# A change to a kernel

A Trainium2 kernel in Tile. Each change is traced through the code before it is run; then its result is given, and at the end why.

## The inputs

From the reference program:

~~~python
D_MODEL = 1024
BATCH = 1
SEQ = 256
DEPTH = 2
N_META = 16
HG_HEADS = 8
HG_DK = 128
HG_DV = D_MODEL // HG_HEADS
HG_DIM_K = HG_HEADS * HG_DK
HG_DIM_V = HG_HEADS * HG_DV
CHUNK = 16
PAD_FRONT = (-N_META) % CHUNK
CONV_DIM = D_MODEL
CONV_WIDTH = 31
D_FF = 2816
N_EXPERTS = 8
TOP_K = 2
D_FF_EXPERT = 3584
N_DENSE = (DEPTH + 1) // 2
N_MOE = DEPTH // 2
DN_ALPHA = (2 * DEPTH) ** 0.25
DN_BETA = (8 * DEPTH) ** -0.25
LN_EPS = 1e-5
RMS_EPS = 1e-6
OFF_Q = 0
OFF_F = OFF_Q + HG_DIM_K
OFF_I = OFF_F + HG_DIM_K
OFF_OG = OFF_I + HG_DIM_V
OFF_CV = OFF_OG + HG_DIM_V
OFF_CG = OFF_CV + CONV_DIM
OFF_GA = OFF_CG + CONV_DIM
OFF_GB = OFF_GA + D_MODEL
IN_COLS = OFF_GB + D_MODEL
kernel_name = "hgrn2_conformer_gated_moe_deepnorm"
~~~

The reference program's inputs, by name, type and shape:

~~~text
x: float32 [1, 256, 1024]
meta_tokens: float32 [16, 1024]
ln_in_g: float32 [1024]
ln_in_b: float32 [1024]
w_in: float32 [2, 1024, 8192]
lower_bounds: float32 [2, 1024]
hg_norm_g: float32 [2, 1024]
w_hg_out: float32 [2, 1024, 1024]
conv_w: float32 [2, 31, 1024]
conv_b: float32 [2, 1024]
conv_ln_g: float32 [2, 1024]
conv_ln_b: float32 [2, 1024]
w_conv_out: float32 [2, 1024, 1024]
w_out: float32 [2, 1024, 1024]
ln1_g: float32 [2, 1024]
ln1_b: float32 [2, 1024]
ffn_w_gate: float32 [1, 1024, 2816]
ffn_w_up: float32 [1, 1024, 2816]
ffn_w_down: float32 [1, 2816, 1024]
moe_router: float32 [1, 1024, 8]
moe_w_gate: float32 [1, 8, 1024, 3584]
moe_w_up: float32 [1, 8, 1024, 3584]
moe_w_down: float32 [1, 8, 3584, 1024]
ln2_g: float32 [2, 1024]
ln2_b: float32 [2, 1024]
~~~

## The kernel

This version passes the check below. Parts that the changes do not touch are left out, as marked.

~~~python
from contextlib import ExitStack
import concourse.bass as bass
import concourse.tile as tile
from concourse import mybir
from concourse.masks import make_identity
F32 = mybir.dt.float32
F32R = mybir.dt.float32r
I32 = mybir.dt.int32
U8 = mybir.dt.uint8
AF = mybir.ActivationFunctionType
ALU = mybir.AluOpType
AX = mybir.AxisListType
PSUM = bass.MemoryType.PSUM
P = 128
D = 1024
KB = D // P
NM = 16
S = 256
T = NM + S
# ... lines 20 to 23 left out
NE = 8
FFE = 3584
# ... lines 26 to 29 left out
CW = 256
CAP = 128
VECS = ["ln_in_g", "ln_in_b", "lower_bounds", "hg_norm_g", "conv_b", "conv_ln_g", "conv_ln_b",
        "ln1_g", "ln1_b", "ln2_g", "ln2_b"]
def f32(ap):
    return ap.bitcast(F32)
# ... lines 36 to 58 left out
    def activation(self, out, in_, func, **k):
        need = self.SETS.get(func)
        if need and need != self.now:
            self.eng.preload_act_table_set(need)
            self.now = need
        return self.eng.activation(out, in_, func, **k)
class Trunk:
    def __init__(self, ctx, tc, I, out, dbg=None):
        self.ctx, self.tc, self.nc, self.I, self.out = ctx, tc, tc.nc, I, out
        self.dbg = dbg or {}
        pool = lambda name, bufs, **k: ctx.enter_context(tc.tile_pool(name=name, bufs=bufs, **k))
# ... lines 70 to 72 left out
        self.hs = pool("halves", 17)
        self.tp = pool("temps", 6)
        self.sp = pool("small", 2)
        self.dp = tc.tile_pool(name="mixer", bufs=1)
        self.mp = None
        self.ps = pool("psum", 3, space=PSUM)
# ... lines 79 to 81 left out
        self.stream, self.fill, self.pend = [], [], []
        self.t_pe = self.t_dve = 0.0
        self.V = Priced(self.nc.vector, self)
        self.A = Tables(self.nc.scalar)
    def name(self, s="t"):
        self.n += 1
        return f"{s}{self.n}"
    def half(self, n, dt=F32, nm="hs", k=4):
        return self.hs.tile([P, k, n], dt, tag="hs", name=self.name(nm))
    def wide(self, n):
        return self.hs.tile([P, 4, n], F32, tag="wide", name=self.name("wide"), bufs=2)
    def halves(self, n, dt=F32, nm="hs"):
        return Halves([self.half(n, dt, nm), self.half(n, dt, nm)])
    def tmp(self, shape, dt=F32):
        return self.tp.tile(shape, dt, tag="tmp", name=self.name("tmp"))
    def mm(self, shape=(P, 512)):
        return self.ps.tile(list(shape), F32, tag="mm", name=self.name("mm"))
    def ca(self, shape=(P, 512)):
        return self.pc.tile(list(shape), F32, tag="ca", name=self.name("ca"))
    def st(self, shape=(P, 512)):
        return self.pst.tile(list(shape), F32, tag="st", name=self.name("st"))
    def pump(self):
        if self.stream:
            try:
                next(self.stream[0])
            except StopIteration:
                self.stream.pop(0)
        self.t_dve = max(self.t_dve, self.t_pe - 6.0)
        while self.fill and self.t_dve < self.t_pe:
            try:
                next(self.fill[0])
            except StopIteration:
                self.fill.pop(0)
    def drain(self, fill=True):
        while self.stream:
            try:
                next(self.stream[0])
            except StopIteration:
                self.stream.pop(0)
        while fill and self.fill:
            try:
                next(self.fill[0])
            except StopIteration:
                self.fill.pop(0)
    def flush(self):
        pend, self.pend = self.pend, []
        for f in pend:
            f()
# ... lines 130 to 132 left out
    def dumph(self, name, hv, n, lo=None):
        if name in self.dbg:
            for i in range(2):
# ... lines 136 to 138 left out
                if lo is not None:
                    self.nc.vector.tensor_tensor(t, a, f32(lo.t[i]), op=ALU.add)
# ... lines 141 to 143 left out
    def split(self, hi, lo, src, eng=None):
        self.A.activation(hi, src, AF.Copy)
        (eng or self.V).tensor_tensor(lo, src, f32(hi), op=ALU.subtract)
    def plan(self):
        I = self.I
# ... lines 149 to 151 left out
        def layer(l):
            wi = I["w_in"][l]
            mat = {n: (wi, i * D) for i, n in enumerate(["Q", "F", "I", "OG", "CV", "CG", "GA", "GB"])}
            mat["CO"], mat["HO"], mat["WO"] = [(I[n][l], 0) for n in ("w_conv_out", "w_hg_out", "w_out")]
            for n, j in self.order:
                w, c = mat[n]
                u.append(cols(w, c + j * CW))
# ... lines 159 to 163 left out
        for j in range(FF // CW):
            u.append(cols(I["ffn_w_gate"][0], j * CW))
            u.append(cols(I["ffn_w_up"][0], j * CW))
        wd = I["ffn_w_down"][0]
        for c in range(4):
            for a, b in ((0, 8), (8, 16), (16, 22)):
                u.append(wd[a * P:b * P, c * CW:(c + 1) * CW].rearrange("(k p) n -> p k n", p=P))
# ... lines 171 to 175 left out
    def load_ahead(self, upto):
        while len(self.loaded) < min(upto, len(self.units)):
            src = self.units[len(self.loaded)]
            t = self.rawp.tile([P, 2048], F32, tag="raw", name=self.name("raw"))
            k, n = src.shape[1], src.shape[2]
            v = t[:, :k * n].rearrange("p (k n) -> p k n", k=k)
            self.nc.sync.dma_start(v, src)
            self.loaded.append((t, k, n))
    def prep(self, upto):
        while len(self.ready) < min(upto, len(self.units)):
# ... lines 186 to 193 left out
            self.ready.append([a[:, :m].rearrange("p (k n) -> p k n", k=k) for a in (hi, lo)])
# ... lines 195 to 202 left out
    def gemm(self, x, lo, n, evac, psums=None, start=True, stop=True, kmap=None, kouter=False):
# ... lines 204 to 207 left out
        ps = psums or [self.mm((P, n)) for _ in range(2)]
        its = [(i, c) for i in range(k) for c in range(2)] if kouter else [(i, c) for c in range(2) for i in range(k)]
        for j, (i, c) in enumerate(its):
            xh, xl = x[0].blk(kmap[i], lo, lo + n), x[1].blk(kmap[i], lo, lo + n)
            a = slice(c * P, (c + 1) * P)
            first, last = start and i == 0, stop and i == k - 1
            nc.tensor.matmul(ps[c], whi[:, i, a], xh, start=first, stop=False)
            nc.tensor.matmul(ps[c], whi[:, i, a], xl, start=False, stop=False)
            nc.tensor.matmul(ps[c], wlo[:, i, a], xh, start=False, stop=last)
            self.t_pe += 3 * n * 0.000427
            if j == k - 1:
                self.flush()
# ... lines 220 to 222 left out
        if evac:
            self.pend.append(lambda: evac(ps))
        return ps
    def consts(self):
        nc, cp, I = self.nc, self.cp, self.I
        self.ident = cp.tile([P, P], F32, name="ident")
        make_identity(nc, self.ident)
        self.ones = cp.tile([P, P], F32, name="ones")
        nc.vector.memset(self.ones, 1.0 / D)
# ... lines 232 to 236 left out
    def level_masks(self):
        nc, cp = self.nc, self.cp
        self.masks = {}
        for h in (0, 1, 2, 4, 8, 16, 32, 64):
            f = self.tmp([P, P])
            if h == 0:
                nc.vector.tensor_copy(f, self.ident)
# ... lines 244 to 255 left out
    def params(self):
        nc, cp, I = self.nc, self.cp, self.I
        rows = self.tmp([P, P])
# ... lines 259 to 273 left out
        pt = self.st()
        nc.tensor.transpose(pt[:, :P], rows, self.ident)
        self.cols = cp.tile([P, P], F32, name="cols")
        nc.vector.tensor_copy(self.cols, pt[:, :P])
        self.cw = []
        for l in range(2):
            a = I["conv_w"][l].rearrange("j (b p) -> (j b) p", p=P)
            t0, t1 = self.tmp([P, P]), self.tmp([P, P])
            nc.scalar.dma_start(t0, a[0:P])
            nc.scalar.dma_start(t1[:120], a[P:248])
            pt = self.st()
            nc.tensor.transpose(pt[:, 0:P], t0, self.ident)
            nc.tensor.transpose(pt[:, P:248], t1[:120], self.ident[:120, :120])
            c = cp.tile([P, TAPS, KB], F32, name=f"cw{l}")
            nc.vector.tensor_copy(c.rearrange("p j b -> p (j b)"), pt[:, :248])
            self.cw.append(c)
    def col(self, nm, b, l=0):
        i = self.colix[nm] + l * KB + b
        return self.cols[:, i:i + 1]
    def lower_bound(self):
# ... lines 294 to 303 left out
        v.tensor_tensor(s, e0, e1, op=ALU.add)
        v.reciprocal(s, s)
        v.tensor_tensor(p0, e0, s, op=ALU.mult)
        v.tensor_tensor(e1, e1, s, op=ALU.mult)
        v.tensor_tensor(lb, p0, e1, op=ALU.add)
# ... lines 309 to 311 left out
        v.tensor_tensor(z, lb, has, op=ALU.mult)
        v.tensor_scalar(m, has, -1.0, 1.0, op0=ALU.mult, op1=ALU.add)
        v.tensor_tensor(z, z, m, op=ALU.add)
        self.A.activation(z, z, AF.Ln)
        v.tensor_scalar(m, m, -1e30, None, op0=ALU.mult)
        v.tensor_tensor(c[:, 0, :], z, m, op=ALU.add)
        v.tensor_scalar(c[:, 1, :], lb, -1.0, 1.0, op0=ALU.mult, op1=ALU.add)
# ... lines 319 to 325 left out
    def tok_stats(self, t, k):
        nc = self.nc
        st = self.sp.tile([P, 2, 6], F32, tag="bst", name=self.name("bst"))
        for c in range(2):
            nc.vector.bn_stats(st[:k, c, :], t[:k, c * 512:(c + 1) * 512])
        mv = self.sp.tile([P, 2], F32, tag="bmv", name=self.name("bmv"))
        nc.vector.bn_aggr(mv[:k], st[:k].rearrange("p c s -> p (c s)"))
        return mv, self.rstd_col(mv, k)
    def load_tokens(self):
        nc, I = self.nc, self.I
        x, m = I["x"][0], I["meta_tokens"]
        self.xt = []
        for i, (a, k) in enumerate(((0, 128), (128, 128), (256, 16))):
            t = self.hs.tile([P, D], F32, tag="hs", name=self.name("xt"))
# ... lines 340 to 344 left out
            self.xt.append((t, a, k))
    def input_norm(self):
        nc = self.nc
        for t, a, k in self.xt:
            mv, r = self.tok_stats(t, k)
            nc.vector.tensor_scalar(t[:k], t[:k], mv[:k, 0:1], r[:k], op0=ALU.subtract, op1=ALU.mult)
        hi, lo = self.halves(T, F32R, "h_hi"), self.halves(T, F32R, "h_lo")
        for b in range(KB):
            pt = self.mm((P, T))
            for t, a, k in self.xt:
                nc.tensor.transpose(pt[:, a:a + k], t[:k, b * P:(b + 1) * P], self.ident[:k, :k])
            f = self.tmp([P, T])
            nc.vector.tensor_scalar(f, pt, self.col("ln_in_g", b), self.col("ln_in_b", b),
                                    op0=ALU.mult, op1=ALU.add)
            self.split(hi.blk(b), lo.blk(b), f)
        return hi, lo
    def norm_sums(self, s, r, first, eng=None):
        nc = self.nc
        s1, s2 = s
        if first:
            self.A.activation(s1, r, AF.Copy)
            self.A.activation(s2, r, AF.Square)
        else:
            q = self.tmp(list(r.shape))
            self.A.activation(q, r, AF.Square)
            eng = eng or self.V
            eng.tensor_tensor(s1, s1, r, op=ALU.add)
            eng.tensor_tensor(s2, s2, q, op=ALU.add)
    def new_sums(self, n):
        t = self.tp.tile([P, 2, n], F32, tag="sums", name=self.name("sums"), bufs=1)
        return t[:, 0, :], t[:, 1, :]
    def norm_stats(self, s, n):
        nc = self.nc
        mu, e2 = self.st((P, n)), self.st((P, n))
        nc.tensor.matmul(mu, self.ones, s[0], start=True, stop=True)
        nc.tensor.matmul(e2, self.ones, s[1], start=True, stop=True)
        v = self.tmp([P, n])
# ... lines 382 to 384 left out
        rs = self.tp.tile([P, n], F32, tag="rstd", name=self.name("rstd"), bufs=1)
        self.A.activation(v, v, AF.Ln, bias=self.eps[:, 0:1])
        self.A.activation(rs, v, AF.Exp, scale=-0.5)
        return mu, rs
    def normed(self, r, mu, rs):
        t = self.tmp(list(r.shape))
        self.V.tensor_tensor(t, r, mu, op=ALU.subtract)
        self.V.tensor_tensor(t, t, rs, op=ALU.mult)
        return t
    def post_norm(self, r, s, g, b):
# ... lines 395 to 397 left out
        for i in range(KB):
            t = self.normed(r.blk(i), mu, rs)
            f = self.tmp([P, T])
# ... lines 401 to 403 left out
    def residual(self, r, h, ps, i, s):
        t = self.tmp([P, T])
        self.V.scalar_tensor_tensor(t, f32(h[1].blk(i)), ALPHA, ps, op0=ALU.mult, op1=ALU.add)
        self.V.scalar_tensor_tensor(r.blk(i), f32(h[0].blk(i)), ALPHA, t, op0=ALU.mult, op1=ALU.add)
        self.norm_sums(s, r.blk(i), i == 0)
    def conv(self, l, u, ready, s, t0, n, out):
        nc = self.nc
        cw = self.cw[l]
        for j in range(4):
# ... lines 413 to 415 left out
            acc = [self.st((P, n)) for _ in range(2)]
            for tap in range(TAPS):
                for c in range(2):
                    b = 2 * j + c
                    src = u.blk(b, t0 + tap, t0 + tap + n)
                    w = cw[:, tap, b:b + 1]
                    if tap == 0:
                        self.V.tensor_scalar(acc[c], src, w, self.col("conv_b", b, l), op0=ALU.mult, op1=ALU.add)
                    else:
                        self.V.scalar_tensor_tensor(acc[c], src, w, acc[c], op0=ALU.mult, op1=ALU.add)
                yield
            for c in range(2):
                b = 2 * j + c
                y = u.blk(b, 0, n)
                self.A.activation(y, acc[c], AF.Copy)
# ... lines 431 to 435 left out
        for b in range(KB):
            t = self.normed(u.blk(b, 0, n), mu, rs)
            f = self.tmp([P, n])
# ... lines 439 to 441 left out
    def forget(self, l, ps, j, c, k):
        nc, V = self.nc, self.V
        e = self.tmp([P, 2, T])
        z = self.tmp([P, 2, T])
        for i in range(2):
            self.A.activation(e[:, i, :], ps[i], AF.Abs)
        self.A.activation(e, e, AF.Exp, scale=-1.0)
        self.A.activation(e, e, AF.Ln, bias=1.0)
        b0 = 2 * j % 4
        cc, kk = c[:, b0:b0 + 2, :], k[:, b0:b0 + 2, :]
        w = None
        if l == 1:
            w = self.tmp([P, 2, T])
# ... lines 455 to 459 left out
        self.A.activation(kk, z, AF.Exp)
        if l == 0:
            return
        e = self.tmp([P, 2, T])
        self.A.activation(e, w, AF.Abs)
        self.A.activation(e, e, AF.Exp, scale=-1.0)
        self.A.activation(e, e, AF.Ln, bias=1.0)
        for i in range(2):
            b = 2 * j + i
            V.tensor_scalar(kk[:, i, :], kk[:, i, :], self.omlb[:, b:b + 1], None, op0=ALU.mult)
        V.scalar_tensor_tensor(w, w, 0.0, e, op0=ALU.max, op1=ALU.add)
        V.tensor_tensor(cc, cc, w, op=ALU.add)
    def values(self, ps, j):
        nc = self.nc
        for i in range(2):
            self.A.activation(self.itmp[i][:, :T], ps[i], AF.Copy)
        def turn():
            for i in range(2):
                pt = self.ca()
                for a in range(3):
                    nc.tensor.transpose(pt[:, a * P:(a + 1) * P], self.itmp[i][:, a * P:(a + 1) * P], self.ident)
                self.A.activation(self.v[:, :, 2 * j + i, :], pt[:, :384].rearrange("p (a v) -> p a v", a=3), AF.Copy)
        self.pend.append(turn)
    def attention(self, hf, c, k, q):
# ... lines 484 to 486 left out
        kq = [self.half(T, nm="kq") for _ in range(2)]
        banks = {}
        def mm_level(lev, ks, qs, tail):
            b = banks[lev] = []
            for blk in range(2):
                p = self.ca((P, 4, P))
# ... lines 493 to 495 left out
                b.append(p)
            self.t_pe += 1.8
            if tail:
                p = self.ca((P, 4, NM))
                for i in range(4):
                    nc.tensor.matmul(p[:NM, i, :], ks[:, i, S:T], qs[:, i, S:T], start=True, stop=True)
                b.append(p)
                self.t_pe += 0.35
        def keep(lev, h):
            b = banks.pop(lev)
            m = self.masks[h]
            for p, dst in zip(b, (a0[:, :, 0:P], a1[:, :, 0:P])):
                V.copy_predicated(dst, m[:, None, :].to_broadcast([P, 4, P]), p)
            if len(b) == 3:
                V.copy_predicated(a2, m[:NM, None, :NM].to_broadcast([NM, 4, NM]), b[2][:NM])
        def level(lev, h):
# ... lines 512 to 519 left out
            (cl, cr), (kl, _), (_, qr), (tl, tr) = parts(c), parts(k), parts(q), parts(t)
            last = (cl[:, :, h - 1:h] if h <= 8 else cl[:, :, :, h - 1:h]).to_broadcast(list(cl.shape))
            def one():
                if h > 1:
                    V.tensor_tensor(tl, last, cl, op=ALU.subtract)
# ... lines 525 to 527 left out
                else:
                    self.A.activation(tl, kl, AF.Copy)
            def two():
                V.tensor_tensor(cr, cr, last, op=ALU.add)
                V.tensor_tensor(tr, tr, qr, op=ALU.mult)
                if h > 1:
                    V.tensor_tensor(tl, tl, kl, op=ALU.mult)
            return one, two, lambda: mm_level(lev, t, t, h <= 8), lambda: keep(lev, h)
        def join_128(lev):
            t = kq[lev % 2]
            last = c[:, :, P - 1:P].to_broadcast([P, 4, P])
            def one():
                V.tensor_tensor(t[:, :, :P], last, c[:, :, :P], op=ALU.subtract)
                self.A.activation(t[:, :, P:T], c[:, :, P:T], AF.Exp)
                self.A.activation(t[:, :, :P], t[:, :, :P], AF.Exp)
            def two():
                V.tensor_tensor(c[:, :, P:S], c[:, :, P:S], last, op=ALU.add)
                V.tensor_tensor(t[:, :, P:T], t[:, :, P:T], q[:, :, P:T], op=ALU.mult)
                V.tensor_tensor(t[:, :, :P], t[:, :, :P], k[:, :, :P], op=ALU.mult)
            def three():
                p = self.ca((P, 4, P))
# ... lines 549 to 551 left out
                banks[lev] = p
            return one, two, three, lambda: self.A.activation(a0[:, :, P:2 * P], banks.pop(lev), AF.Copy)
        def join_256(lev):
            t, tq = kq[lev % 2], kq[1 - lev % 2]
            last = c[:, :, S - 1:S].to_broadcast([P, 4, S])
            def one():
                V.tensor_tensor(t[:, :, :S], last, c[:, :, :S], op=ALU.subtract)
                self.A.activation(t[:, :, :S], t[:, :, :S], AF.Exp)
            def two():
                V.tensor_tensor(t[:, :, :S], t[:, :, :S], k[:, :, :S], op=ALU.mult)
            def three():
                p = self.ca((P, 2, 4, NM))
# ... lines 564 to 568 left out
                banks[lev] = p
            def four():
                p = banks.pop(lev)
                V.tensor_copy(a0[:, :, S:T], p[:, 0])
                V.tensor_copy(a1[:, :, P:P + NM], p[:, 1])
            return one, two, three, four
        none = lambda: None
        steps = [(none, none, lambda: mm_level(-1, k, q, True), lambda: keep(-1, 0))]
        steps += [level(i, h) for i, h in enumerate((1, 2, 4, 8, 16, 32, 64))]
# ... lines 578 to 590 left out
    def heads(self, sog, o, t0, n):
        nc, V = self.nc, self.V
        prev = None
        for hd in range(NH + 1):
            if prev:
                ph, pp, sq = prev
                ms = self.ca((P, n))
                nc.tensor.matmul(ms, self.ones_h, sq, start=True, stop=True)
            cur = None
            if hd < NH:
                p = self.ca((P, T))
# ... lines 602 to 606 left out
            if prev:
                rs = self.tmp([P, n])
                self.A.activation(rs, ms, AF.Ln, bias=self.eps[:, 1:2])
                self.A.activation(rs, rs, AF.Exp, scale=-0.5)
                f = self.tmp([P, n])
                V.tensor_tensor(f, pp[:, t0:T], rs, op=ALU.mult)
                V.tensor_tensor(f, f, sog.blk(ph), op=ALU.mult)
                self.split(o[0].blk(ph), o[1].blk(ph), f)
            prev = None
            if cur:
                sq = self.tmp([P, n])
# ... lines 618 to 620 left out
    def mixer(self, l, h):
# ... lines 622 to 625 left out
        u = Halves([self.wide(T + PADL) for _ in range(2)])
# ... lines 627 to 629 left out
        self.fill.append(self.conv(l, u, ready, self.new_sums(n), t0, n, yc))
        c = Halves([None, None])
        k, q = Halves([None, None]), Halves([None, None])
        sg = {}
        def gate(ps, j):
            sg[j] = self.tmp([P, 2, T])
            for i in range(2):
                self.A.activation(sg[j][:, i, :], ps[i], AF.Sigmoid)
        def value(ps, j):
            for i in range(2):
                V.tensor_tensor(u.blk(2 * j + i, PADL, T + PADL), ps[i], sg[j][:, i, :], op=ALU.mult)
            ready.add(j)
        def copy_out(dst, fn=None):
            def f(ps, j):
                for i in range(2):
                    self.A.activation(dst.blk(2 * j + i), ps[i], AF.Copy)
# ... lines 646 to 653 left out
        def qfi(hf):
# ... lines 655 to 662 left out
            if hf == 0:
                self.flush()
                for nm, x in (("c", c), ("k", k), ("q", q)):
                    self.dumph(f"{nm}{l}", Halves([x.t[0], x.t[0]]), T)
            self.pend.append(lambda: self.stream.append(self.attention(hf, c.t[hf], k.t[hf], q.t[hf])))
# ... lines 668 to 673 left out
        def gained(hf):
            self.A.activation(sog.t[hf], sog.t[hf], AF.Silu)
            for b in range(4 * hf, 4 * hf + 4):
                self.A.activation(sog.blk(b), sog.blk(b), AF.Copy, scale=self.col("hg_norm_g", b, l))
# ... lines 678 to 685 left out
        while self.fill:
            try:
                next(self.fill[0])
            except StopIteration:
                self.fill.pop(0)
        self.dumph(f"yc{l}", yc[0], n, yc[1])
        o = self.halves(n, F32R, "o_hi"), self.halves(n, F32R, "o_lo")
        self.stream.append(self.heads(sog, o, t0, n))
        def conv_out(ps, j):
            for i in range(2):
                b = 2 * j + i
                V.tensor_tensor(m.blk(b), m.blk(b), ps[i], op=ALU.mult)
        for j in range(4):
            self.gemm(yc, 0, n, lambda ps, j=j: conv_out(ps, j))
        self.flush()
# ... lines 701 to 703 left out
        def merge(ps, j):
            for i in range(2):
                b = 2 * j + i
                f = self.tmp([P, n])
                V.tensor_tensor(f, ga.blk(b), ps[i], op=ALU.mult)
                V.tensor_tensor(f, f, m.blk(b), op=ALU.add)
                self.split(mx[0].blk(b), mx[1].blk(b), f)
        for j in range(4):
            self.gemm(o, 0, n, lambda ps, j=j: merge(ps, j))
        self.flush()
        self.dumph(f"mx{l}", mx[0], n, mx[1])
        return mx
    def out_proj0(self, h, mx):
        r, s = Halves([self.wide(T) for _ in range(2)]), self.new_sums(T)
        def evac(ps, j):
            for i in range(2):
                self.residual(r, h, ps[i], 2 * j + i, s)
        for j in range(4):
            self.gemm(mx, 0, T, lambda ps, j=j: evac(ps, j), kouter=j == 0)
        self.flush()
        return self.post_norm(r, s, "ln1_g", "ln1_b")
    def ffn(self, h):
        nc, V = self.nc, self.V
        nb = FF // P
        gh = [self.half(T, F32R, "f_hi") for _ in range((nb + 3) // 4)]
        gl = [self.half(T, F32R, "f_lo") for _ in range((nb + 3) // 4)]
        hid = Halves(gh), Halves(gl)
        gs = {}
        def gate(ps, j):
            gs[j] = self.tmp([P, 2, T])
            for i in range(2):
                self.A.activation(gs[j][:, i, :], ps[i], AF.Silu)
        def up(ps, j):
            f = self.tmp([P, 2, T])
            for i in range(2):
                b = 2 * j + i
                V.tensor_tensor(f[:, i, :], gs[j][:, i, :], ps[i], op=ALU.mult)
                self.split(hid[0].blk(b), hid[1].blk(b), f[:, i, :])
        for j in range(FF // CW):
            self.gemm(h, 0, T, lambda ps, j=j: gate(ps, j), kouter=j == 0)
            self.gemm(h, 0, T, lambda ps, j=j: up(ps, j))
        self.flush()
        r, s = Halves([self.wide(T) for _ in range(2)]), self.new_sums(T)
        def evac(ps, c):
            for i in range(2):
                self.residual(r, h, ps[i], 2 * c + i, s)
        for c in range(4):
            ps = None
            for a, b in ((0, 8), (8, 16), (16, 22)):
                ps = self.gemm(hid, 0, T, (lambda ps, c=c: evac(ps, c)) if b == 22 else None, psums=ps,
                               start=a == 0, stop=b == 22, kmap=list(range(a, b)), kouter=c == 0)
        self.flush()
        return self.post_norm(r, s, "ln2_g", "ln2_b")
    def bcast_rows(self, *names):
# ... lines 758 to 764 stand in the diff
        nc = self.nc
        mv, rs = self.tok_stats(r, P)
        nc.vector.tensor_scalar(r, r, mv[:, 0:1], rs, op0=ALU.subtract, op1=ALU.mult)
        nc.vector.tensor_tensor(r, r, self.gb[g], op=ALU.mult)
        nc.vector.tensor_tensor(r, r, self.gb[b], op=ALU.add)
    def residual_tok(self, h):
        nc = self.nc
        res = [self.hs.tile([P, D], F32, tag="wide", name=self.name("res"), bufs=2) for _ in range(2)]
        for b in range(KB):
            f = self.tmp([P, S])
            nc.vector.tensor_tensor(f, f32(h[0].blk(b, NM, T)), f32(h[1].blk(b, NM, T)), op=ALU.add)
            pt = self.ca()
            for tt in range(2):
                nc.tensor.transpose(pt[:, tt * P:(tt + 1) * P], f[:, tt * P:(tt + 1) * P], self.ident)
            for tt in range(2):
                self.A.activation(res[tt][:, b * P:(b + 1) * P], pt[:, tt * P:(tt + 1) * P], AF.Copy, scale=ALPHA)
        return res
    def out_proj1(self, mx, res):
        nc = self.nc
        def evac(ps, j):
            for tt in range(2):
                v = res[tt][:, j * CW:(j + 1) * CW]
                nc.vector.tensor_tensor(v, ps[tt], v, op=ALU.add)
        for j in range(4):
            whi, wlo = self.unit()
            ps = []
            for tt in range(2):
                p = self.mm((P, CW))
                for k in range(KB):
                    a = mx[0].blk(k, tt * P, (tt + 1) * P), mx[1].blk(k, tt * P, (tt + 1) * P)
                    nc.tensor.matmul(p, a[0], whi[:, k, :], start=k == 0, stop=False)
                    nc.tensor.matmul(p, a[0], wlo[:, k, :], start=False, stop=False)
                    nc.tensor.matmul(p, a[1], whi[:, k, :], start=False, stop=k == KB - 1)
                ps.append(p)
            self.flush()
            self.prep(self.used + 2)
            self.pend.append(lambda ps=ps, j=j: evac(ps, j))
        self.flush()
        for tt in range(2):
            self.tok_norm(res[tt], "ln1_g", "ln1_b")
        return res
    def moe_consts(self):
        nc, cp, I = self.nc, self.cp, self.I
        self.iota = cp.tile([P, 2 * P], F32, name="iota")
        nc.gpsimd.iota(self.iota, pattern=[[1, 2 * P]], base=0, channel_multiplier=0, allow_small_or_imprecise_dtypes=True)
        self.before = cp.tile([P, P], F32, name="before")
        nc.gpsimd.memset(self.before, 1.0)
# ... lines 812 to 815 left out
        self.tie = cp.tile([P, NE, NE], F32, name="tie")
        nc.gpsimd.memset(self.tie, 1.0)
        nc.gpsimd.affine_select(out=self.tie, in_=self.tie, compare_op=ALU.is_ge, fill=0.0, base=-1,
                                pattern=[[1, NE], [-1, NE]], channel_multiplier=0)
        self.rt = cp.tile([P, KB, NE], F32, name="rt")
        nc.gpsimd.dma_start(self.rt, I["moe_router"][0].rearrange("(k p) e -> p k e", p=P))
    def rank(self, out, x):
        v = self.nc.vector
        gt = self.tmp([P, NE, NE])
        eq = self.tmp([P, NE, NE])
        xj = x[:, None, :].to_broadcast([P, NE, NE])
        xe = x[:, :, None].to_broadcast([P, NE, NE])
        v.tensor_tensor(eq, xj, xe, op=ALU.is_equal)
        v.tensor_tensor(gt, xj, xe, op=ALU.is_gt)
        v.tensor_tensor(eq, eq, self.tie, op=ALU.mult)
        v.tensor_tensor(gt, gt, eq, op=ALU.add)
        v.tensor_reduce(out, gt, axis=AX.X, op=ALU.add)
    def route(self, ht):
        nc, cp = self.nc, self.cp
        v = nc.vector
        lp = self.st((P, 2, NE))
        for tt in range(2):
            for g in range(2):
                pt = self.ca((P, 4, P))
                for i in range(4):
                    k = 4 * g + i
                    nc.tensor.transpose(pt[:, i, :], ht[tt][:, k * P:(k + 1) * P], self.ident)
                hT = self.tmp([P, 4, P])
                if g:
                    self.A.activation(hT, pt, AF.Copy)
                else:
                    v.tensor_copy(hT, pt)
                for i in range(4):
                    nc.tensor.matmul(lp[:, tt, :], hT[:, i, :], self.rt[:, 4 * g + i, :],
                                     start=g + i == 0, stop=g == 1 and i == 3)
        small = lambda nm, sh: cp.tile(sh, F32, name=nm)
        lg, rk, sel = small("lg", [P, 2, NE]), small("rk", [P, 2, NE]), small("sel", [P, 2, NE])
        v.tensor_copy(lg, lp)
        for tt in range(2):
            self.rank(rk[:, tt], lg[:, tt])
        v.tensor_scalar(sel, rk, 1.5, None, op0=ALU.is_lt)
        pp = self.st((P, 3, NE))
# ... lines 858 to 862 left out
        cnt, er = small("cnt", [P, NE]), small("er", [P, NE])
        v.tensor_copy(cnt, pp[:, 2, :])
        self.rank(er, cnt)
        at = small("at", [P, NE, NE])
        v.tensor_tensor(at, er[:, None, :].to_broadcast([P, NE, NE]),
                        self.iota[:, :NE, None].to_broadcast([P, NE, NE]), op=ALU.is_equal)
        def sorted_by_count(out, x):
            t = self.tmp([P, NE, NE])
            v.tensor_tensor(t, at, x[:, None, :].to_broadcast([P, NE, NE]), op=ALU.mult)
            v.tensor_reduce(out, t, axis=AX.X, op=ALU.add)
        ei, n = small("ei", [P, 2, NE]), cp.tile([P, 2, NE], I32, name="ein")
        sorted_by_count(ei[:, 0], self.iota[:, :NE])
        v.tensor_copy(n[:, 0], ei[:, 0])
        self.expert = [nc.values_load(n[0:1, 0, p:p + 1], engines=[mybir.EngineType.SP], min_val=0, max_val=NE - 1)
                       for p in range(NE)]
        key, self.key = small("key", [P, 2, NE]), small("keyp", [P, 2, NE])
        v.scalar_tensor_tensor(key, pp[:, 0:2, :], 1.0, sel, op0=ALU.add, op1=ALU.mult)
        v.tensor_scalar(key, key, -1.0, None, op0=ALU.add)
        for tt in range(2):
            sorted_by_count(self.key[:, tt], key[:, tt])
        self.prep_moe = lambda: self.gates(lg, sel, sorted_by_count)
        sorted_by_count(ei[:, 1], cnt)
        v.tensor_copy(n[:, 1], ei[:, 1])
        self.count = n[:, 1]
    def gates(self, lg, sel, sorted_by_count):
        nc, v = self.nc, self.nc.vector
        small = lambda nm, sh: self.cp.tile(sh, F32, name=nm)
        mx, ex, sm = small("mx", [P, 2]), small("ex", [P, 2, NE]), small("sm", [P, 2])
        v.tensor_reduce(mx, lg, axis=AX.X, op=ALU.max)
        v.tensor_tensor(ex, lg, mx[:, :, None].to_broadcast([P, 2, NE]), op=ALU.subtract)
        self.A.activation(ex, ex, AF.Exp)
        v.tensor_tensor(ex, ex, sel, op=ALU.mult)
        v.tensor_reduce(sm, ex, axis=AX.X, op=ALU.add)
        v.reciprocal(sm, sm)
        v.tensor_tensor(ex, ex, sm[:, :, None].to_broadcast([P, 2, NE]), op=ALU.mult)
        self.gate = small("gatep", [P, 2, NE])
        for tt in range(2):
            sorted_by_count(self.gate[:, tt], ex[:, tt])
    def moe_units(self, seq):
        I = self.I
        G = FFE // 512
        u = []
        for kind, p, g in seq:
            e = bass.ds(self.expert[p], 1)
            for h in range(2):
                if kind == "d":
                    r = (4 * g + 2 * h) * P
                    src = I["moe_w_down"][0, e, r:r + 2 * P, :]
                else:
                    src = I["moe_w_gate" if kind == "g" else "moe_w_up"][0, e, 4 * h * P:(4 * h + 4) * P, g * 512:(g + 1) * 512]
# ... lines 913 to 926 stand in the diff
            for i, p in enumerate(ps):
                self.nc.vector.tensor_scalar(oh[:, tt, i, :], self.iota[:, :width], key[:, tt, p:p + 1], None,
                                             op0=ALU.is_equal)
        return oh
# ... lines 931 to 963 stand in the diff
                f()
        else:
            self.tasks += todo
# ... lines 967 to 976 stand in the diff
        if kind != "d":
            x = self.x[p][0]
            banks = [self.mm((P, 512)) for _ in range(2 if wide else 1)]
        if kind == "d":
            fh, fl = self.hid.pop((p, g))
        for h in range(2):
            whi, wlo = self.unit()
            if kind == "d":
                for j, y in enumerate(self.y[p]):
                    for i in range(2):
                        b = 2 * h + i
# ... lines 988 to 994 stand in the diff
            else:
                for j in range(4 if wide else 1):
                    for i in range(4):
                        a, b = x[0](4 * h + i), x[1](4 * h + i)
                        first, last = h == 0 and i == 0, h == 1 and i == 3
                        if wide:
                            dst = banks[j // 2][:, (j % 2) * CW:(j % 2 + 1) * CW]
                            w = slice(j * P, (j + 1) * P)
                            first = first and j % 2 == 0
                            nc.tensor.matmul(dst, whi[:, i, w], a, start=first, stop=False, skip_group_check=True)
                            nc.tensor.matmul(dst, whi[:, i, w], b, start=False, stop=False, skip_group_check=True)
                            nc.tensor.matmul(dst, wlo[:, i, w], a, start=False, stop=last, skip_group_check=True)
                        else:
                            nc.tensor.matmul(banks[0], a, whi[:, i, :], start=first, stop=False)
                            nc.tensor.matmul(banks[0], a, wlo[:, i, :], start=False, stop=False)
                            nc.tensor.matmul(banks[0], b, whi[:, i, :], start=False, stop=last)
            if h == 0:
                self.flush()
            self.prep(self.used + 2)
        if kind == "g":
# ... lines 1015 to 1035 stand in the diff
                self.hid[p, g] = fh, fl
# ... lines 1037 to 1043 stand in the diff
                pt = self.ca((P, 4, P))
                for i in range(4):
                    nc.tensor.transpose(pt[:, i, :], f[:, i * P:(i + 1) * P], self.ident)
                def split():
                    self.split(fh, fl, pt)
# ... lines 1049 to 1054 stand in the diff
        _, box, i = self.x[p]
        oh = box["oh"]
        width = oh.shape[3]
        parts = []
        for y in ys:
            yh, yl = self.four(F32R), self.four(F32R)
            for c in range(2):
                w = slice(c * 512, (c + 1) * 512)
# ... lines 1063 to 1075 stand in the diff
                z = self.ca((P, 512))
                k = 0
                for j in range(m):
                    for part in parts[j]:
                        nc.tensor.matmul(z, ot[:, j, tt, :], part[:, w], start=k == 0, stop=k == 2 * m - 1)
                        k += 1
                a = self.acc[tt][:, w]
# ... lines 1083 to 1101 stand in the diff
            if self.tasks:
# ... lines 1103 to 1112 stand in the diff
            for tt in range(2):
                self.split(hh[tt], hl[tt], ht[tt])
# ... lines 1115 to 1126 stand in the diff
        self.wide = set()
        def rest(p):
            self.gather([p], key2, CAP, now=True)
            seq = self.moe_seq([p])
            self.units += self.moe_units(seq)
            self.moe_run(seq, {})
        n1 = nc.values_load(self.count[0:1, 1:2], min_val=0, max_val=S)
        with self.tc.If(n1 > CAP):
            rest(1)
            n2 = nc.values_load(self.count[0:1, 2:3], min_val=0, max_val=S)
            with self.tc.If(n2 > CAP):
                rest(2)
        for tt in range(2):
            self.tok_norm(ht[tt], "ln2_g", "ln2_b")
            nc.sync.dma_start(self.out[0, tt * P:(tt + 1) * P, :], ht[tt])
    def run(self):
        nc, cp = self.nc, self.cp
        self.plan()
        self.load_tokens()
        self.load_ahead(3)
        self.consts()
        self.params()
        h = self.input_norm()
        self.dumph("h0", h[0], T, h[1])
        self.lower_bound()
        self.level_masks()
        dp = self.dp.__enter__()
        self.v = dp.tile([P, 3, NH, P], F32, name="v")
        self.att0 = dp.tile([P, NH, T], F32, name="att0")
        self.att1 = dp.tile([P, NH, P + NM], F32, name="att1")
        self.att2 = dp.tile([NM, NH, NM], F32, name="att2")
        for t in (self.att0, self.att1, self.att2):
            nc.gpsimd.memset(t, 0.0)
        self.itmp = [dp.tile([P, 384], F32, name=f"itmp{i}") for i in range(2)]
        for t in self.itmp:
            nc.gpsimd.memset(t[:, T:], 0.0)
        self.moe_consts()
        with self.tc.manual_schedule():
            self.prep(2)
            mx = self.mixer(0, h)
            h = self.out_proj0(h, mx)
            self.dumph("h1", h[0], T, h[1])
            h = self.ffn(h)
            self.dumph("h2", h[0], T, h[1])
            mx = self.mixer(1, h)
        self.dp.__exit__(None, None, None)
        self.mp = self.ctx.enter_context(self.tc.tile_pool(name="moe", bufs=2))
        with self.tc.manual_schedule():
            self.bcast_rows("ln1_g", "ln1_b")
            ht = self.out_proj1(mx, self.residual_tok(h))
        for tt in range(2):
            self.dump(f"h3_{tt}", ht[tt])
        self.moe(ht)
def trunk(tc, I, out, dbg=None):
# ... lines 1181 to 1185 left out
def kernel(**inputs):
# ... lines 1187 to 1191 left out
    for name in _INS:
        a = np.ascontiguousarray(inputs[name])
        arrays[f"in_{name}_dram"] = a
        aps[name] = nc.dram_tensor(f"in_{name}_dram", a.shape, mybir.dt.from_np(a.dtype), kind="ExternalInput").ap()
    out = nc.dram_tensor("out_0_dram", (1, S, D), F32, kind="ExternalOutput").ap()
# ... lines 1197 to 1200 left out
~~~

## The check

Each version is built for the chip and then run in the instruction-level simulator with its race detector on. The run must end, and the outputs must be finite and agree with the reference within bounds. A version can fail by a data race, a semaphore race, a deadlock, NaN or inf, wrong values, a read of memory that it has not written, or a refusal by the build. The simulator fills memory that was never written with NaN and refuses most reads of bytes that still belong to an earlier tile. Tile gives a tile its slot at its first write; tiles of one tag take their slots in the order in which the code first writes them, while other ready work may be reordered; a deadlock over slots is found when the kernel is built. The race detector takes semaphore waits and drains, with what follows from them, as order. Queue order serves between TensorE's matmuls and transposes, except in the row-tile case below; on another engine it does not order a compute instruction's write after an earlier compute instruction's read, whatever the distance. It also counts as data races, when nothing orders them, two engines on one PSUM bank and 32-partition quadrant, reads included; two matmuls from different row tiles of one tiling mode into one bank and quadrant; and two Pool instructions in which different Q7 cores both read or both write the same 16 partitions, the cores being counted from each operand's start partition. A wait on an engine's compute instruction covers its earlier compute instructions. Most reads of SBUF or PSUM bytes last written under another tensor's name are refused, padding included.

## Change 1, to the kernel above

~~~diff
--- before.py
+++ after.py
@@ -758,7 +758,7 @@
         nc = self.nc
         self.gb = {}
         for nm in names:
-            t = self.mp.tile([P, D], F32, tag="gb", name=self.name("gb"))
+            t = self.four(F32)
             nc.gpsimd.dma_start(t, self.I[nm][1:2, :].to_broadcast([P, D]))
             self.gb[nm] = t
     def tok_norm(self, r, g, b):
@@ -913,14 +913,24 @@
                 u.append(src.rearrange("e (k p) n -> p (e k) n", p=P))
         return u
     @staticmethod
-    def moe_seq(positions):
+    def moe_seq(positions, wide=False):
         G = FFE // 512
-        seq, last = [], None
-        for p in positions:
+        seq = [("g", 0, 0), ("u", 0, 0)] if wide else []
+        held = [("d", 0, 0)] if wide else []
+        for n, p in enumerate(positions):
+            more = wide and n + 1 < G
             for g in range(G):
-                seq += [("g", p, g), ("u", p, g)] + ([("d", *last)] if last else [])
-                last = p, g
-        return seq + [("d", *last)]
+                seq += [("g", p, g)] + held + [("u", p, g)]
+                held = []
+                if g:
+                    seq.append(("d", p, g - 1))
+                if more and g == 2:
+                    seq.append(("g", 0, n + 1))
+            if more:
+                seq.append(("u", 0, n + 1))
+                held = [("d", 0, n + 1)]
+            seq.append(("d", p, G - 1))
+        return seq
     def one_hot(self, ps, key, width):
         oh = self.mp.tile([P, 2, len(ps), width], F32R, tag="oh", name=self.name("oh"), bufs=2)
         for tt in range(2):
@@ -931,33 +941,37 @@
     def gather(self, ps, key, width, now=False):
         nc = self.nc
         n = len(ps) * width
-        xs, box = [[None, None], [None, None]], {}
+        per = D // width
+        xs, box = {}, {}
         def tiles():
             box["oh"] = self.one_hot(ps, key, width)
-            for part in range(2):
-                for j in range(2):
-                    xs[part][j] = self.hs.tile([P, 4, n], F32R, tag="hs", name=self.name("xg"))
+            for p in ps:
+                for part in range(2):
+                    for j in range(KB // per):
+                        xs[p, part, j] = self.hs.tile([P, per, width], F32R, tag="hs", name=self.name("xg"))
         def slice_(kk, part):
             def f():
                 if kk + part == 0:
                     tiles()
                 src, oh = self.parts[part], box["oh"]
-                pt = self.ca((P, 2, n))
+                pt = self.ca((P, 2, len(ps), width))
                 for i in range(2):
                     k = 2 * kk + i
                     for tt in range(2):
-                        nc.tensor.matmul(pt[:, i, :], src[tt][:, k * P:(k + 1) * P], oh[:, tt], start=tt == 0, stop=tt == 1)
-                dst = xs[part][kk // 2][:, 2 * (kk % 2):2 * (kk % 2) + 2, :]
-                if part:
-                    self.pend.append(lambda: self.A.activation(dst, pt, AF.Copy))
-                else:
-                    self.pend.append(lambda: nc.vector.tensor_copy(dst, pt))
+                        nc.tensor.matmul(pt[:, i], src[tt][:, k * P:(k + 1) * P], oh[:, tt], start=tt == 0, stop=tt == 1)
+                def evac():
+                    for i, p in enumerate(ps):
+                        dst = xs[p, part, 2 * kk // per][:, 2 * kk % per:2 * kk % per + 2, :]
+                        if part:
+                            self.A.activation(dst, pt[:, :, i], AF.Copy)
+                        else:
+                            nc.vector.tensor_copy(dst, pt[:, :, i])
+                self.pend.append(evac)
                 if now:
                     self.flush()
             return f
         for i, p in enumerate(ps):
-            self.x[p] = [[lambda k, part=part, i=i: xs[part][k // 4][:, k % 4, i * width:(i + 1) * width]
-                          for part in range(2)], box, i]
+            self.x[p] = [[lambda k, part=part, p=p: xs[p, part, k // per][:, k % per, :] for part in range(2)], box, i]
         todo = [slice_(kk, part) for kk in range(4) for part in range(2)]
         if now:
             for f in todo:
@@ -967,10 +981,10 @@
     def moe_item(self, kind, p, g, wide):
         nc = self.nc
         G = FFE // 512
-        if kind == "d" and g == 0:
+        if kind == "d" and wide:
+            self.y[p] = [[self.ca((P, 512)) for _ in range(2)], [self.st((P, 512)) for _ in range(2)]]
+        elif kind == "d" and g == 0:
             self.y[p] = [[self.st((P, 512)) for _ in range(2)]]
-            if wide:
-                self.y[p].append([self.ca((P, 512)) for _ in range(2)])
         while kind == "d" and (p, g) not in self.hid:
             self.flush()
             self.second()
@@ -988,7 +1002,7 @@
                         w = slice(j * P, (j + 1) * P)
                         for c in range(2):
                             cc = slice(c * 512, (c + 1) * 512)
-                            first, last = g == 0 and b == 0, g == G - 1 and b == 3
+                            first, last = b == 0 and (wide or g == 0), b == 3 and (wide or g == G - 1)
                             nc.tensor.matmul(y[c], fh[:, b, w], whi[:, i, cc], start=first, stop=False)
                             nc.tensor.matmul(y[c], fh[:, b, w], wlo[:, i, cc], start=False, stop=False)
                             nc.tensor.matmul(y[c], fl[:, b, w], whi[:, i, cc], start=False, stop=last)
@@ -1015,21 +1029,36 @@
             self.pend.append(lambda: self.silu(p, g, banks))
         elif kind == "u":
             self.pend.append(lambda: self.times(p, g, banks, wide))
+        elif wide:
+            self.pend.append(lambda: self.gain(p, g, self.y[p]))
         elif g == G - 1:
             self.pend.append(lambda: self.finish(p))
+    def gain(self, p, g, ys):
+        if g == 0:
+            self.sum = [self.four(F32) for _ in ys]
+        for s, y in zip(self.sum, ys):
+            for c in range(2):
+                w = s[:, c * 512:(c + 1) * 512]
+                if g == 0:
+                    self.A.activation(w, y[c], AF.Copy)
+                else:
+                    self.nc.vector.tensor_tensor(w, w, y[c], op=ALU.add)
+        if g == FFE // 512 - 1:
+            self.y[p] = [[s[:, c * 512:(c + 1) * 512] for c in range(2)] for s in self.sum]
+            self.finish(p)
     def silu(self, p, g, banks):
         t = self.four(F32) if len(banks) == 2 else self.tmp([P, 512])
         for i, b in enumerate(banks):
             self.A.activation(t[:, i * 512:(i + 1) * 512], b, AF.Silu)
-        self.sg = t
+        self.sg[p] = t
     def four(self, dt):
-        return self.mp.tile([P, D], dt, tag="four", name=self.name("four"), bufs=4)
+        return self.mp.tile([P, D], dt, tag="four", name=self.name("four"), bufs=6)
     def times(self, p, g, banks, wide):
         nc = self.nc
         if wide:
             f = self.four(F32)
             for i, b in enumerate(banks):
-                nc.vector.tensor_tensor(f[:, i * 512:(i + 1) * 512], self.sg[:, i * 512:(i + 1) * 512], b, op=ALU.mult)
+                nc.vector.tensor_tensor(f[:, i * 512:(i + 1) * 512], self.sg[p][:, i * 512:(i + 1) * 512], b, op=ALU.mult)
             fh, fl = [self.hs.tile([P, 4, CW], F32R, tag="hs", name=self.name("fw")) for _ in range(2)]
             def split():
                 self.split(fh, fl, f.rearrange("p (b n) -> p b n", b=4))
@@ -1037,7 +1066,7 @@
             self.pend2.append(split)
         else:
             f = self.tmp([P, 512])
-            nc.vector.tensor_tensor(f, self.sg, banks[0], op=ALU.mult)
+            nc.vector.tensor_tensor(f, self.sg[p], banks[0], op=ALU.mult)
             fs = self.hs.tile([P, 2, 4, P], F32R, tag="hs", name=self.name("fs"))
             fh, fl = fs[:, 0], fs[:, 1]
             def turn():
@@ -1049,6 +1078,15 @@
                     self.hid[p, g] = fh, fl
                 self.pend.append(split)
             self.pend2.append(turn)
+    def turned(self, oh, i, m):
+        ot = self.tmp([P, m, 2, P], F32R)
+        def turn():
+            pt = self.ca((P, m, 2, P))
+            for j in range(m):
+                for tt in range(2):
+                    self.nc.tensor.transpose(pt[:, j, tt, :], f32(oh[:, tt, i, j * P:(j + 1) * P]), self.ident)
+            self.pend.append(lambda: self.A.activation(ot, pt, AF.Copy))
+        return ot, [turn]
     def finish(self, p):
         nc = self.nc
         ys = self.y.pop(p)
@@ -1063,13 +1101,7 @@
                 self.split(yh[:, w], yl[:, w], y[c])
             parts.append((yh, yl))
         m = len(ys)
-        ot = self.tmp([P, m, 2, P], F32R)
-        def turn():
-            pt = self.ca((P, m, 2, P))
-            for j in range(m):
-                for tt in range(2):
-                    nc.tensor.transpose(pt[:, j, tt, :], f32(oh[:, tt, i, j * P:(j + 1) * P]), self.ident)
-            self.pend.append(lambda: self.A.activation(ot, pt, AF.Copy))
+        ot, todo = (self.ot.pop(p), []) if p in self.ot else self.turned(oh, i, m)
         def back(tt, c):
             def f():
                 w = slice(c * 512, (c + 1) * 512)
@@ -1083,19 +1115,22 @@
                 self.pend.append(lambda: nc.vector.scalar_tensor_tensor(a, z, self.gate[:, tt, p:p + 1], a,
                                                                         op0=ALU.mult, op1=ALU.add))
             return f
-        self.tasks = [turn] + [back(tt, c) for tt in range(2) for c in range(2)] + self.tasks
+        self.tasks = todo + [back(tt, c) for tt in range(2) for c in range(2)] + self.tasks
     def second(self):
         late, self.pend2 = self.pend2, []
         for f in late:
             f()
-    def moe_run(self, seq, start):
-        for kind, p, g in seq:
+    def moe_run(self, seq, start, ahead=0):
+        for n, (kind, p, g) in enumerate(seq):
             if kind == "g" and g == 0 and p in start:
                 start[p]()
             self.moe_item(kind, p, g, p in self.wide)
             self.second()
-            if self.tasks:
-                self.tasks.pop(0)()
+            for _ in range(4 if n < ahead else 1):
+                if self.tasks:
+                    self.tasks.pop(0)()
+                    if n < ahead:
+                        self.flush()
         while self.pend or self.pend2 or self.tasks:
             self.flush()
             self.second()
@@ -1103,10 +1138,10 @@
                 self.tasks.pop(0)()
     def moe(self, ht):
         nc = self.nc
-        self.x, self.y, self.hid, self.tasks, self.pend2, self.acc = {}, {}, {}, [], [], ht
+        self.x, self.y, self.hid, self.sg, self.tasks, self.pend2, self.acc = {}, {}, {}, {}, [], [], ht
         with self.tc.manual_schedule():
             self.route(ht)
-            seq = self.moe_seq(range(NE))
+            seq = self.moe_seq(range(1, NE), True)
             self.units += self.moe_units(seq)
             self.load_ahead(self.used + 3)
             hh, hl = [[self.hs.tile([P, D], F32R, tag="hs", name=self.name("hp")) for _ in range(2)] for _ in range(2)]
@@ -1115,12 +1150,16 @@
             self.parts = hh, hl
             self.wide = {0}
             self.gather([0], self.key, 2 * CAP, now=True)
+            ot, todo = self.turned(self.x[0][1]["oh"], 0, 2)
+            todo[0]()
+            self.ot = {0: ot}
             self.prep_moe()
             self.prep(self.used + 2)
             for tt in range(2):
                 nc.gpsimd.tensor_scalar(ht[tt], ht[tt], ALPHA, None, op0=ALU.mult)
-            pairs = {0: [1, 2], 2: [3, 4], 4: [5, 6], 6: [7]}
-            self.moe_run(seq, {p: (lambda q=q: self.gather(q, self.key, CAP)) for p, q in pairs.items()})
+            self.gather([1, 2], self.key, CAP)
+            pairs = {2: [3, 4], 4: [5, 6], 6: [7]}
+            self.moe_run(seq, {p: (lambda q=q: self.gather(q, self.key, CAP)) for p, q in pairs.items()}, 2)
             self.bcast_rows("ln2_g", "ln2_b")
         key2 = self.cp.tile([P, 2, NE], F32, name="key2")
         nc.vector.tensor_scalar(key2, self.key, -float(CAP), None, op0=ALU.add)
~~~

### Trace

1. The diff, in order:
 - `bcast_rows`: gain and bias rows move from tag "gb" to tag "four" in pool "moe".
 - `moe_seq`: expert 0 (wide) is spread among experts 1 to 7.
 - `gather`: "hs" tiles become one set per expert, `[P, per, width]`, and the PSUM tile becomes 4-D.
 - `moe_item`: the wide "d" takes two "ca" and two "st" banks per group, with start and stop per group.
 - `gain`: new; sums groups into two "four" tiles, then calls `finish`.
 - `silu`, `times`: `self.sg` is keyed by expert. "four" goes from 4 to 6 bufs.
 - `turned`: the one-hot transpose is lifted out of `finish`, with `ot` in "tmp".
 - `moe_run`, `moe`: four tasks per item for the first two items, and the first pair is gathered as tasks.

2. Sequence by hand.
 - Start: g00, u00, g10, d00, u10, g11, u11, d10, g12, u12, d11, g01 (expert 0, group 1).
 - End of expert 1: g16, u16, d15, u(0,1), d16. Expert 2 opens with g20, d(0,1), u20.
 - `more` holds for n = 0 to 5, so expert 0 gets groups 1 to 6. The last is d(0,6), inside expert 7: g70, d(0,6), u70.
 - All seven groups of all eight experts occur once. `moe_units(seq)` follows the same list, so weights match items.

3. Gather indices.
 - Width 256: per = 4, j in 0..1, tile 4*256*4 = 4096 bytes. Width 128: per = 8, j = 0, tile 8*128*4 = 4096 bytes. Both fit the "hs" half of 4*272*4 = 4352 bytes.
 - For kk = 3, width 128: index 6//8 = 0, columns 6:8. For width 256: index 6//4 = 1, columns 2:4. The reader uses k//per and k%per, the same places.
 - PSUM is 2*2*128*4 = 2048 bytes, one bank. Group i = 1 starts only after i = 0 has stopped, so its start flag clearing the bank's bits harms nothing, as the Trainium skill's PSUM page describes.
 - Is x[1] written before g10? Items 0 and 1 pop four slices each and flush after each, so all eight evacuations are issued. Closed.

4. "hs" slots, 17 of them. `parts` hold 4 throughout, x[0] holds 4 until u(0,6). At expert 2, x[2] holds 2 and x[3], x[4] hold 4: 14. Wide `fh, fl` add 2. The narrow `fs` of (1,6) has had its last reader, d16, issued before the wide split writes. The peak is 16 or 17. x[1] was last read in u16, before the new pair is first written. It fits.

5. Wide PSUM groups. d(0,g) starts each of its four banks at b = 0 and stops at b = 3, because `wide` makes both tests per group. `gain` reads all four at the next item's flush. The first group copies and later groups add. Pool sizes of `pc` and `pst` are in lines left out. The old code held two "ca" banks for y while also taking "ca" for `z`, so a third exists. During d(0,6), pt, then z, is the third user; pt is evacuated at the h = 0 flush before z is taken. On these counts the banks suffice.

6. "oh" (2 bufs) and `ot`. Is expert 0's one-hot still read once [3,4] takes a slot? `finish(0)` touches only `oh.shape`, as `self.ot.pop(0)` supplies the transpose. The real readers were the gather and the early turn. `ot` keeps one of six "tmp" slots over the run. Slots come from a free pool, so five go on circulating. Its `pend` activation is flushed by the first task's flush at the latest. Closed.

7. "four" in the middle of the run. `self.sum` holds 2. The wide silu tile written after g(0,n+1) holds 1 until `times`, and `f` adds 1 until its split. A narrow `finish(p)` adds `yh, yl`, 2, until its fourth back task. With everything live at once that is 6. The ln1 rows are last read in `tok_norm`, before this. In the rare branches ln2 rows take 2 and a narrow finish 2. These all fit.

8. "four" at the end of expert 0. Does `finish(0)` fit beside `finish(6)`?
 - d66 appends `finish(6)` to `pend`. Item g70 flushes it after h = 0: `yh6, yl6` are written at once by `self.split(yh[:, w], yl[:, w], y[c])`, and `self.tasks` becomes turn, back(0,0), back(0,1), back(1,0), back(1,1). After g70, `self.tasks.pop(0)()` runs turn.
 - d(0,6) appends `gain` to `pend`. One pop runs back(0,0).
 - u70 flushes after its h = 0 matmuls, so `gain(0, 6, ...)` runs, adds the last group, sets `self.y[0]` to views of the two `sum` tiles and calls `finish(0)` directly.
 - At that point back(0,1), back(1,0) and back(1,1) of expert 6 are still in `self.tasks`; each reads both `yh6` and `yl6`. Neither is released.

9. Count inside `finish(0)`, slot by slot.
 - Before: sum0, sum1, yh6, yl6 = 4 of 6.
 - First ys entry: yh0, yl0 are written, 6 of 6. After both halves are split, sum0 has had its last reader.
 - Second entry: the ScalarE activation first writes yh1 into sum0's slot: 6 of 6 again, with sum1, yh6, yl6, yh0, yl0, yh1.
 - Next, `tensor_tensor(lo, src, f32(hi), ...)` first writes yl1, which needs a seventh place. sum1 is an input of this very instruction and of the c = 1 half. yh0, yl0 and yh1 are read by expert 0's back tasks, created only when `finish(0)` ends. yh6 and yl6 wait for three back tasks, popped only after u70.

10. Can an earlier release close it? `pend` at u70's flush holds gain and one accumulate of back(0,0); neither drains the tasks. The `ahead` argument is 2, so extra pops happen only for items 0 and 1. The gather tasks of [7] were queued at g60 and ran during expert 6, so they delay nothing, and skipping them frees nothing. This region is under `manual_schedule()`, where each engine keeps the code's order, and `finish(0)` puts expert 0's back tasks, which read `yl1`, in front of the remaining ones, so on TensorE the remaining back matmuls of expert 6 come behind matmuls that wait for the blocked write. The wait has no exit on this order.

11. Weighing. The index, PSUM and "hs" changes close on their counts. The "four" tag is demanded seven times with six slots at `finish(0)`, on the ordinary path whatever the data. A slot wait whose release is itself held behind the waiting write should be found as a deadlock when the kernel is built, before any value is computed. The doubt left is whether the scheduler might move expert 6's back tasks ahead, which the printed lines do not suggest.

Verdict before the run: it deadlocks (chance of passing: 17 in 100).

### Result

The version deadlocked.

~~~text
DeadlockException: Deadlock detected!
Tile raw2545_17880 (needed by I-17881, InstDMACopy from kernel.py::182) is waiting for a slot of tag 'raw' of pool 'raw' (bufs=3); all of that tag's slots are held by raw2524_17771, raw2533_17811, raw2536_17841.
Tile four2544_17874 (needed by I-17876, InstTensorTensor from kernel.py::52) is waiting for a slot of tag 'four' of pool 'moe' (bufs=6); all of that tag's slots are held by four1258_10606, four2518_17746, four2519_17747, four2541_17867, four2542_17868, four2543_17873.
If the tiles on a line above must be live at the same time, raise bufs= for their tag or give some of them another tag.
  line 1236, in kernel: with tile.TileContext(nc) as tc:
~~~

## Trying a fix

Step 9 found this fault. `four2544` is `yl1`; `four1258` is `sum1`; `four2518` and `four2519` are `yh6`, `yl6`; `four2541` to `four2543` are `yh0`, `yl0`, `yh1`. Queued weight loads explain the `raw` line. Expert 6's tasks must be issued before `finish(0)`, without more space.

~~~diff
--- before.py
+++ after.py
@@ -1045,4 +1045,7 @@
                     self.nc.vector.tensor_tensor(w, w, y[c], op=ALU.add)
         if g == FFE // 512 - 1:
+            while self.tasks:
+                self.tasks.pop(0)()
+                self.flush()
             self.y[p] = [[s[:, c * 512:(c + 1) * 512] for c in range(2)] for s in self.sum]
             self.finish(p)
~~~

The three remaining back tasks now precede `finish(0)`, so `yh6` and `yl6` are free and its demand stays within six. The nested flush is sound because `flush` detached the old list. The accumulate of back(0,0) comes later but touches another region. It still holds one "ca" bank; the wide banks were read just before, so three likely suffice. No space is added. The main risk is a fault in the experts or branches that the first build never reached. Chance of passing: 86 in 100.

The patched version passed the check.

The run confirms that issuing back(0,1), back(1,0) and back(1,1) first ends the slot wait; the patched version was not run on a chip. It cures the fault and gives up spreading those tasks over later items: their matmuls now stand between the halves of `u70`. "must be issued before `finish(0)`" is too strong: with six slots it is enough, by the count of step 9, that they are issued before the first write of `yl1`. By the same count `bufs=7` should also do, if the space allows; neither was run. The "ca" count rested on left-out lines.

## Why change 1 failed

A tag can have at most `bufs` live tiles, here six by `bufs=6` and by the message, and in this build, under `manual_schedule()`, the slot wait was not met by releases that the code issues later.

The original kernel ran the same line of `finish` with `bufs=4`. Its wide sums stayed in PSUM and expert 0 finished first, so four tiles were enough.

On a chip. The build stops while the instructions are being ordered, so no program exists and nothing reaches a chip.

The trace in hindsight. The forecast was right, and by the real cause. Steps 8 and 9 decided it, and they hold. One reason in step 5 is false: the old code split all of expert 0's banks in `finish(0)` before any back task took `z`, and expert 0 came first, so `z` never stood beside its two "ca" banks. What shows a third "ca" bank is the old gather of [1, 2], whose `pt` was still being taken after `d00` had written those two. The step's conclusion stands. Step 5 also rested on `pc` and `pst` sizes in left-out lines, and step 10 on a reading of `manual_schedule()` that the code shown does not define. The first result settles that doubt for this case: nothing moved expert 6's back tasks ahead. Step 4's peak of 16 or 17 is too high: the wide `fh, fl` of (0,1) are last read in d(0,1), before x[3] and x[4] are written, and those of (0,2) are written after u26, the last reader of x[2], so the 14 and the wide 2 never stand together. The printed code gives 15, with one narrow `fs`, and the step's conclusion stands. The trace did not foresee the "raw" wait. It named no second fault, and the run of the patched version showed none.

To carry over. When an accumulator moves from PSUM into a rotating tag and an item's finish is called directly from another's flush, count that tag's live tiles up to the last tile that the finish writes, including its own and those still read by the previous item's queued tasks, against `bufs`.
